# A change to a kernel

A Trainium2 kernel in Tile. Each change is traced through the code before it is run; then its result is given, and at the end why.

## The inputs

From the reference program:

~~~python
D_MODEL = 2048
BATCH = 1
SEQ = 256
DEPTH = 2
HEAD_DIM = 128
N_HEADS_TOTAL = D_MODEL // HEAD_DIM
N_FOX = N_HEADS_TOTAL // 2
N_DIFF = N_HEADS_TOTAL - N_FOX
FOX_WIDTH = N_FOX * HEAD_DIM
DIFF_WIDTH = N_DIFF * HEAD_DIM
MIX_WIDTH = FOX_WIDTH + DIFF_WIDTH
DIFF_QK_DIM = HEAD_DIM // 2
D_FF = 4 * D_MODEL
ROPE_THETA = 500000.0
ROT_DIM = DIFF_QK_DIM // 4
BLOCK_Q = 128
ALPHA = (2.0 * DEPTH) ** 0.25
BETA = (8.0 * DEPTH) ** -0.25
LN_EPS = 1e-5
RMS_EPS = 1e-5
ADA_SCALE = 0.5
_SIZES = [FOX_WIDTH, FOX_WIDTH, FOX_WIDTH, N_FOX, DIFF_WIDTH, DIFF_WIDTH, DIFF_WIDTH]
IN_COLS = sum(_SIZES)
_SPLITS = [int(v) for v in np.cumsum(_SIZES)[:-1]]
kernel_name = "hybrid_fox_diffattn_deepnorm_adaln"
_drawn_inputs = setup_inputs
def setup_inputs(seed: int = 0) -> dict:
    key = jax.random.key(seed)
    ks = jax.random.split(key, 20)
    f32 = jnp.float32
    x = jax.random.normal(ks[0], (BATCH, SEQ, D_MODEL), f32)
    c = jax.random.normal(ks[1], (BATCH, D_MODEL), f32)
    positions = jnp.broadcast_to(jnp.arange(SEQ, dtype=jnp.int32)[None, :], (BATCH, SEQ))
    w_ada = jax.random.normal(ks[2], (DEPTH, D_MODEL, 6 * D_MODEL), f32) * (ADA_SCALE * D_MODEL ** -0.5)
    b_ada = jax.random.normal(ks[3], (DEPTH, 6 * D_MODEL), f32) * 0.02
    col_scale = jnp.concatenate([
        jnp.ones((2 * FOX_WIDTH,), f32), jnp.full((FOX_WIDTH,), BETA, f32),
        jnp.ones((N_FOX + 2 * DIFF_WIDTH,), f32), jnp.full((DIFF_WIDTH,), BETA, f32)])
    w_in = jax.random.normal(ks[4], (DEPTH, D_MODEL, IN_COLS), f32) * (D_MODEL ** -0.5) * col_scale
    b_f = 2.0 + 0.5 * jax.random.normal(ks[5], (DEPTH, N_FOX), f32)
    lambda_q1 = jax.random.normal(ks[6], (DEPTH, DIFF_QK_DIM), f32) * 0.1
    lambda_k1 = jax.random.normal(ks[7], (DEPTH, DIFF_QK_DIM), f32) * 0.1
    lambda_q2 = jax.random.normal(ks[8], (DEPTH, DIFF_QK_DIM), f32) * 0.1
    lambda_k2 = jax.random.normal(ks[9], (DEPTH, DIFF_QK_DIM), f32) * 0.1
    subln_g = 1.0 + 0.02 * jax.random.normal(ks[10], (DEPTH, HEAD_DIM), f32)
    w_o = jax.random.normal(ks[11], (DEPTH, MIX_WIDTH, D_MODEL), f32) * (MIX_WIDTH ** -0.5) * BETA
    ln1_g = 1.0 + 0.02 * jax.random.normal(ks[12], (DEPTH, D_MODEL), f32)
    ln1_b = 0.02 * jax.random.normal(ks[13], (DEPTH, D_MODEL), f32)
    w_up = jax.random.normal(ks[14], (DEPTH, D_MODEL, D_FF), f32) * (D_MODEL ** -0.5)
    w_down = jax.random.normal(ks[15], (DEPTH, D_FF, D_MODEL), f32) * (D_FF ** -0.5) * BETA
    ln2_g = 1.0 + 0.02 * jax.random.normal(ks[16], (DEPTH, D_MODEL), f32)
    ln2_b = 0.02 * jax.random.normal(ks[17], (DEPTH, D_MODEL), f32)
    return {"x": x, "c": c, "positions": positions, "w_ada": w_ada, "b_ada": b_ada,
            "w_in": w_in, "b_f": b_f, "lambda_q1": lambda_q1, "lambda_k1": lambda_k1,
            "lambda_q2": lambda_q2, "lambda_k2": lambda_k2, "subln_g": subln_g,
            "w_o": w_o, "ln1_g": ln1_g, "ln1_b": ln1_b, "w_up": w_up, "w_down": w_down,
            "ln2_g": ln2_g, "ln2_b": ln2_b}
def setup_inputs(seed=0):
    import zlib
    import numpy as np
    out = dict(_drawn_inputs(seed))
    spreads = {}
    factors = {'b_f': 198.592,
     'lambda_q1': 39.584,
     'lambda_k1': 4.29,
     'lambda_q2': 7.972,
     'lambda_k2': 4.619,
     'subln_g': 8.0}
    for name, (base, spread) in spreads.items():
        noise = np.random.default_rng([zlib.crc32(name.encode()), seed]).standard_normal(out[name].shape)
        drawn = base * np.exp(spread * noise) if base else spread * noise
        out[name] = __import__('jax').numpy.asarray(drawn.astype(out[name].dtype))
    for name, factor in factors.items():
        out[name] = (out[name] * factor).astype(out[name].dtype)
    return out
~~~

## The kernel

This version passes the check below.

~~~python
import math
from contextlib import ExitStack
import numpy as np
import concourse.bass as bass
import concourse.tile as tile
from concourse import mybir
from concourse.masks import make_identity
from concourse._compat import with_exitstack
F32 = mybir.dt.float32
F32R = mybir.dt.float32r
I32 = mybir.dt.int32
AF = mybir.ActivationFunctionType
ALU = mybir.AluOpType
PSUM = bass.MemoryType.PSUM
P = 128
D = 2048
S = 256
NT = S // P
KT = D // P
DEPTH = 2
HD = 128
NF = 8
ND = 8
FW = NF * HD
DFF = 4 * D
GRP = 2048
ROT = 16
HALF = ROT // 2
THETA = 500000.0
ALPHA = (2.0 * DEPTH) ** 0.25
LN_EPS = 1e-5
RMS_EPS = 1e-5
BIG = 1e30
CW = 512
OFF_FQ, OFF_FK, OFF_FV = 0, FW, 2 * FW
OFF_FF = 3 * FW
OFF_DQ = OFF_FF
OFF_DK = OFF_DQ + FW
OFF_DV = OFF_DK + FW
RAW_BUFS = 7
W_BUFS = 3
G_BUFS = 10
E1_BUFS = 8
E2_BUFS = 5
PASSES = [(0, 4), (4, 8), (8, 12), (12, 16)]
SKIP = 2
AHEAD = 10
TAIL = (8, 12)
OTAIL = 8
HOLDS = {(0, 3): 6, (1, 0): 12, (1, 3): 12}
LEAD = 8
WAIT = ((50, 0), (40, 40))
GAP = 2
LATER = 2
PREP = 3
FSTART = 3
STEP = ((2, 2), (2, 2))
RATES = ((0.8, 0.8, 1.0, 0.6, 1.2), (1.1, 0.53, 0.64, 0.25))
def lambda_init(layer):
    return 0.8 - 0.6 * math.exp(-0.3 * layer)
def short(v, bits):
    m, e = math.frexp(v)
    return math.ldexp(float(round(m * 2**bits)), e - bits)
@with_exitstack
def decoder(ctx: ExitStack, tc: tile.TileContext, x, c, positions, w_ada_T, w_ada_G, b_ada, w_in, w_f, b_f,
            lambda_q1, lambda_k1, lambda_q2, lambda_k2, subln_g, w_o, ln1_g, ln1_b, w_up, w_down,
            ln2_g, ln2_b, out):
    nc = tc.nc
    const = ctx.enter_context(tc.tile_pool(name="const", bufs=1))
    big = ctx.enter_context(tc.tile_pool(name="big", bufs=1))
    wp = ctx.enter_context(tc.tile_pool(name="wp", bufs=1))
    gp = ctx.enter_context(tc.tile_pool(name="gp", bufs=1))
    sm = ctx.enter_context(tc.tile_pool(name="sm", bufs=2))
    psum = ctx.enter_context(tc.tile_pool(name="psum", bufs=4, space=PSUM))
    def bank():
        return psum.tile([P, 512], F32, tag="bank", name="bank", bufs=4)
    def mm():
        return psum.tile([P, 512], F32, tag="mm", name="mm", bufs=4)
    def g4(shape, name, dtype=F32):
        return gp.tile(shape, dtype, tag="g4", name=name, bufs=G_BUFS)
    def e1(shape, name, dtype=F32):
        return sm.tile(shape, dtype, tag="e1", name=name, bufs=E1_BUFS)
    def e2(shape, name):
        return sm.tile(shape, F32, tag="e2", name=name, bufs=E2_BUFS)
    crow = e1([KT, P], "crow")
    nc.sync.dma_start(crow, c.rearrange("b (a p) -> (b a) p", p=P))
    ident = const.tile([P, P], F32, name="ident")
    make_identity(nc, ident)
    pc = bank()
    nc.tensor.transpose(pc[:, 0:KT], crow, ident[0:KT, 0:KT])
    cact = const.tile([P, KT], F32, name="cact")
    nc.scalar.activation(cact, pc[:, 0:KT], AF.Silu)
    xacc = big.tile([P, NT, D], F32, name="xacc")
    one = const.tile([P, 1], F32, name="one")
    nc.vector.memset(one, 1.0)
    ones_r = const.tile([P, P], F32R, name="ones_r")
    nc.vector.memset(ones_r.bitcast(F32), 1.0)
    badaT = []
    def bias_T(l):
        r1 = e1([96, P], "r1")
        nc.sync.dma_start(r1, b_ada[l].rearrange("(a p) -> a p", p=P))
        pv = bank()
        nc.tensor.transpose(pv[:, 0:96], r1, ident[0:96, 0:96])
        bT = const.tile([P, 96], F32, name=f"badaT{l}")
        nc.vector.tensor_copy(bT, pv[:, 0:96])
        badaT.append(bT)
    def split_w(raw, a, b, into=None):
        if into is None:
            wh = wp.tile([P, a, b], F32R, tag="wh", name="wh", bufs=W_BUFS)
            wl = wp.tile([P, a, b], F32R, tag="wl", name="wl", bufs=W_BUFS)
        else:
            wh, wl = into
        nc.scalar.copy(wh, raw)
        nc.vector.tensor_sub(wl, raw, wh.bitcast(F32))
        return wh, wl
    def wload(src, a, b, into=None):
        raw = wp.tile([P, a, b], F32, tag="raw", name="raw", bufs=RAW_BUFS)
        nc.sync.dma_start(raw, src)
        return split_w(raw, a, b, into)
    def ada_add(acc, raw, kt, fresh):
        k = cact[:, kt:kt + 1]
        if fresh:
            nc.vector.tensor_scalar(acc, raw, k, None, ALU.mult)
        else:
            nc.vector.scalar_tensor_tensor(acc, raw, k, acc, ALU.mult, ALU.add)
    def ada_T(l, vec, kt0):
        acc = gp.tile([P, 2, CW], F32, tag="acc", name="acc", bufs=1)
        for kt in range(KT):
            raw = wp.tile([P, 2, CW], F32, tag="raw", name="rawa", bufs=RAW_BUFS)
            nc.sync.dma_start(raw, w_ada_T[l, vec // 3, kt0 // 4, kt])
            ada_add(acc, raw, kt, kt == 0)
            if kt < KT - 1:
                yield 1
        def finish():
            pss = []
            for i in range(2):
                ps = bank()
                for f in range(4):
                    nc.tensor.transpose(ps[:, f * P:(f + 1) * P], acc[:, i, f * P:(f + 1) * P], ident)
                pss.append(ps)
            yield
            for i, ps in enumerate(pss):
                red = sm.tile([P, 4], F32, tag="red", name="red")
                nc.vector.reduce_sum(red, ps.rearrange("p (f k) -> p f k", f=4), axis=mybir.AxisListType.X)
                s0 = (vec + i) * KT + kt0
                nc.vector.scalar_tensor_tensor(modT[l, vec + i][:, kt0:kt0 + 4], red, float(i),
                                               badaT[l][:, s0:s0 + 4], ALU.add, ALU.add)
        pending[(l, vec, kt0)] = [0, finish()]
        yield 1
    def ada_G(l, vec):
        gates[l, vec] = []
        for half in range(2):
            c0 = vec * D + half * 1024
            acc = gp.tile([P, 1024], F32, tag="acc", name="acc", bufs=1)
            nc.gpsimd.memset(acc, 0.0)
            nc.sync.dma_start(acc[0:1, :], b_ada[l:l + 1, c0:c0 + 1024])
            for kt in range(KT):
                raw = wp.tile([P, 1024], F32, tag="raw", name="rawa", bufs=RAW_BUFS)
                nc.sync.dma_start(raw, w_ada_G[l, vec // 3, half, kt])
                ada_add(acc, raw, kt, False)
                if kt < KT - 1:
                    yield 1
            hi, lo = split_w(acc.unsqueeze(1), 1, 1024)
            g = g4([P, 1024], f"gate{l}_{vec}_{half}")
            gates[l, vec].append(g)
            def finish(g=g, hi=hi, lo=lo):
                for q in range(2):
                    qs = slice(q * CW, (q + 1) * CW)
                    ps = bank()
                    nc.tensor.matmul(ps, lhsT=ones_r, rhs=hi[:, 0, qs], start=True, stop=False)
                    nc.tensor.matmul(ps, lhsT=ones_r, rhs=lo[:, 0, qs], start=False, stop=True)
                    nc.scalar.activation(g[:, qs], ps, AF.Identity, bias=one)
                yield
            pending[(l, vec, "gate", half)] = [0, finish()]
            yield 1
    modT = {}
    gates = {}
    ready = set()
    pending = {}
    side = []
    rate = [0.0, 0.0]
    later = []
    hold = [0]
    nop = lambda: None
    def want_mod(l, vec, kts=range(0, KT, 4)):
        for v in (vec, vec + 1):
            if (l, v) not in modT:
                modT[l, v] = const.tile([P, KT], F32, name=f"mod{l}_{v}")
        return [ada_T(l, vec, kt0) for kt0 in kts]
    def side_rate(per_block):
        rate[0] = per_block
    def settle(*keys):
        for k in list(keys or pending):
            while k in pending and (keys or pending[k][0] <= count[0]):
                if next(pending[k][1], keys) is keys:
                    del pending[k]
                    ready.add(k)
                elif not keys:
                    pending[k][0] = count[0] + LATER
                    break
    def side_pop():
        settle()
        try:
            return next(side[0])
        except StopIteration:
            side.pop(0)
            return 0
    def side_step():
        rate[1] += rate[0]
        while rate[1] >= 1.0 and side:
            rate[1] -= side_pop()
        if not side:
            rate[1] = 0.0
    def side_flush():
        while side:
            side_pop()
        settle(*pending)
    def gate_part(key, half):
        side_until(key + ("gate", half))
        return gates[key][half]
    def side_until(*keys):
        while True:
            settle(*keys)
            if all(k in ready for k in keys):
                break
            side_pop()
    tasks = []
    count = [0]
    def spawn(gen, after=0):
        tasks.append([count[0] + after, gen])
    def run_tasks(now=None):
        for t in list(tasks):
            if t[0] <= count[0] or now:
                try:
                    t[0] = count[0] + next(t[1])
                except StopIteration:
                    tasks.remove(t)
    def finish_tasks():
        while tasks:
            run_tasks(True)
    def block(src, a, b, into=None, quiet=False):
        count[0] += 1
        run_tasks()
        settle()
        if hold[0] > 0:
            hold[0] -= 1
        elif not quiet:
            side_step()
        if later:
            later.pop(0)()
        return wload(src, a, b, into)
    def mm3(o, hi, lo, wh, wl, start, stop):
        nc.tensor.matmul(o, lhsT=hi, rhs=wh, start=start, stop=False)
        nc.tensor.matmul(o, lhsT=hi, rhs=wl, start=False, stop=False)
        nc.tensor.matmul(o, lhsT=lo, rhs=wh, start=False, stop=stop)
    def proj(po, lhs, wrows, c0, kt0, kt1, first=True, last=True):
        for kb in range(kt0, kt1, 2):
            wh, wl = block(wrows(kb, c0), 2, CW)
            need_h(kb + AHEAD)
            for j in range(2):
                kt = kb + j
                for t in range(NT):
                    mm3(po[t], lhs(kt, 0, t), lhs(kt, 1, t), wh[:, j, :], wl[:, j, :],
                        first and kt == kt0, last and kt == kt1 - 1)
    def proj_T(po, hT, wrows, c0, kt0, kt1, first=True, last=True):
        for kb in range(kt0, kt1, 2):
            wh, wl = block(wrows(kb, c0), 2, CW)
            need_h(kb + AHEAD)
            for j in range(2):
                kt = kb + j
                for f in range(4):
                    cs = slice(f * P, (f + 1) * P)
                    o = po[f // 2][:, (f % 2) * S:(f % 2 + 1) * S]
                    nc.tensor.matmul(o, lhsT=wh[:, j, cs], rhs=hT[:, kt, 0, :],
                                     start=first and kt == kt0 and f % 2 == 0, stop=False)
                    nc.tensor.matmul(o, lhsT=wh[:, j, cs], rhs=hT[:, kt, 1, :], start=False, stop=False)
                    nc.tensor.matmul(o, lhsT=wl[:, j, cs], rhs=hT[:, kt, 0, :], start=False,
                                     stop=last and kt == kt1 - 1 and f % 2 == 1)
    def proj_tail(po, lhs, wrows, c0, kt0, kt1, done):
        room = big.tile([P, 4, 2, 2, CW], F32R, tag="hT", name="room")
        ws = []
        for i, kb in enumerate(range(kt0, kt1, 2)):
            ws.append(block(wrows(kb, c0), 2, CW, (room[:, i, 0], room[:, i, 1]) if i < 4 else None))
        for t in range(NT):
            for kt in range(kt0, kt1):
                wh, wl = ws[(kt - kt0) // 2]
                j = (kt - kt0) % 2
                mm3(po[t], lhs(kt, 0, t), lhs(kt, 1, t), wh[:, j, :], wl[:, j, :], False, kt == kt1 - 1)
            done(t)
    def blocks_of(w, first=0):
        return lambda kb, c0: w[c0 // CW, (first + kb) // 2]
    mask = const.tile([P, 2, P], F32, name="mask")
    tri = const.tile([P, 2, P], F32, name="tri")
    sel = const.tile([P, NF], F32, name="sel")
    FL = const.tile([P, S], F32R, name="FL")
    FG = const.tile([P, S], F32, name="FG")
    rowc = const.tile([4 * NF, 5], F32, name="rowc")
    mhalf = const.tile([P, 2], F32, name="mhalf")
    sinT = const.tile([P, NT, HALF], F32, name="sinT")
    cosT = const.tile([P, NT, HALF], F32, name="cosT")
    neglam = const.tile([P, DEPTH], F32, name="neglam")
    subg = const.tile([P, DEPTH], F32, name="subg")
    bfb = const.tile([P, DEPTH, NF], F32, name="bfb")
    lnT = const.tile([P, 4, DEPTH, KT], F32, name="lnT")
    def masks():
        nc.gpsimd.memset(mhalf, -0.5)
        nc.gpsimd.memset(mask, 0.0)
        nc.gpsimd.affine_select(out=mask[:, 1, :], in_=mask[:, 1, :], compare_op=ALU.is_ge, fill=BIG,
                                base=0, pattern=[[-1, P]], channel_multiplier=1)
        nc.gpsimd.memset(tri, 1.0)
        nc.gpsimd.affine_select(out=tri[:, 0, :], in_=tri[:, 0, :], compare_op=ALU.is_ge, fill=0.0,
                                base=0, pattern=[[1, P]], channel_multiplier=-1)
        nc.gpsimd.memset(sel, 0.0)
        nc.gpsimd.memset(FL.bitcast(F32), 0.0)
        nc.gpsimd.memset(FG, 0.0)
        for i in range(4):
            nc.gpsimd.affine_select(out=sel, in_=sel, compare_op=ALU.not_equal, fill=1.0, base=-NF * i,
                                    pattern=[[-1, NF]], channel_multiplier=1)
        nc.gpsimd.memset(rowc, 1.0)
        for i in range(4):
            for base, sign in ((-NF * i, 1), (NF * (i + 1) - 1, -1)):
                nc.gpsimd.affine_select(out=rowc[:, i:i + 1], in_=rowc[:, i:i + 1], compare_op=ALU.is_ge,
                                        fill=0.0, base=base, pattern=[[0, 1]], channel_multiplier=sign)
        nc.gpsimd.affine_select(out=rowc[:, 4:5], in_=rowc[:, 4:5], compare_op=ALU.is_ge, fill=0.0,
                                base=-2 * NF, pattern=[[0, 1]], channel_multiplier=1)
    def constants():
        pos_i = const.tile([P, NT], I32, name="pos_i")
        nc.sync.dma_start(pos_i, positions[0].rearrange("(t p) -> p t", p=P))
        yield
        pos_f = const.tile([P, NT], F32, name="pos_f")
        nc.vector.tensor_copy(pos_f, pos_i)
        inv_freq = np.float32(THETA) ** (-np.arange(0, ROT, 2, dtype=np.float32) / np.float32(ROT))
        shp = [P, NT, HALF]
        ang = const.tile(shp, F32, name="ang")
        for i in range(HALF):
            nc.vector.tensor_scalar(ang[:, :, i], pos_f, float(inv_freq[i]), None, ALU.mult)
        RND = 1.5 * 2.0**23
        turn = const.tile(shp, F32, name="turn")
        nc.vector.tensor_scalar(turn, ang, 1.0 / (2 * math.pi), None, ALU.mult)
        nc.vector.tensor_scalar(turn, turn, RND, None, ALU.add)
        nc.vector.tensor_scalar(turn, turn, -RND, None, ALU.add)
        th = const.tile(shp, F32, name="th")
        nc.vector.tensor_scalar(th, turn, RND * 2.0**11, None, ALU.add)
        nc.vector.tensor_scalar(th, th, -RND * 2.0**11, None, ALU.add)
        tl = const.tile(shp, F32, name="tl")
        nc.vector.tensor_sub(tl, turn, th)
        c1 = short(2 * math.pi, 11)
        c2 = short(2 * math.pi - c1, 11)
        c3 = 2 * math.pi - c1 - c2
        for part, coef in ((th, c1), (tl, c1), (th, c2), (tl, c2), (turn, c3)):
            nc.vector.scalar_tensor_tensor(ang, part, -coef, ang, ALU.mult, ALU.add)
        PI_IN = 3.1415925
        nc.vector.tensor_scalar(ang, ang, PI_IN, -PI_IN, ALU.min, ALU.max)
        nc.scalar.activation(sinT, ang, AF.Sin)
        nc.scalar.activation(cosT, ang, AF.Sin, scale=0.5)
        nc.vector.tensor_mul(cosT, cosT, cosT)
        nc.vector.tensor_scalar(cosT, cosT, -2.0, 1.0, ALU.mult, ALU.add)
        r2 = e1([P, P], "r2")
        for i, v in enumerate((ln1_g, ln1_b, ln2_g, ln2_b)):
            nc.sync.dma_start(r2[i * 32:(i + 1) * 32], v.rearrange("l (a p) -> (l a) p", p=P))
            yield
        pv = bank()
        nc.tensor.transpose(pv[:, 0:P], r2, ident)
        nc.vector.tensor_copy(lnT, pv[:, 0:P].rearrange("p (v l a) -> p v l a", v=4, l=DEPTH))
        nc.sync.dma_start(bfb, b_f.rearrange("(o l) n -> o l n", o=1).broadcast_to([P, DEPTH, NF]))
        yield
        nc.sync.dma_start(subg, subln_g.rearrange("l p -> p l"))
        yield
        dots = const.tile([P, 2, DEPTH], F32, name="dots")
        for i, (a, b) in enumerate(((lambda_q1, lambda_k1), (lambda_q2, lambda_k2))):
            ta = e1([P, DEPTH, 64], "ta")
            tb = e1([P, DEPTH, 64], "tb")
            for dst, v in ((ta, a), (tb, b)):
                nc.sync.dma_start(dst, v.rearrange("(o l) n -> o l n", o=1).broadcast_to([P, DEPTH, 64]))
                yield
            nc.vector.tensor_mul(ta, ta, tb)
            nc.vector.reduce_sum(dots[:, i, :], ta, axis=mybir.AxisListType.X)
        ex = const.tile([P, 2, DEPTH], F32, name="ex")
        nc.scalar.activation(ex, dots, AF.Exp)
        nc.vector.tensor_sub(neglam, ex[:, 1, :], ex[:, 0, :])
        for l in range(DEPTH):
            nc.vector.tensor_scalar(neglam[:, l:l + 1], neglam[:, l:l + 1], -lambda_init(l), None, ALU.add)
            nc.vector.tensor_scalar(subg[:, l:l + 1], subg[:, l:l + 1], 1.0 - lambda_init(l), None, ALU.mult)
        bias_T(1)
    h_steps = [None, KT, KT]
    def need_h(upto):
        while h_steps[1] < min(upto, h_steps[2]):
            h_steps[1] = next(h_steps[0])
    turned = {}
    def turn(k2):
        pt = bank().rearrange("p (a s) -> p a s", a=2)
        for j in range(2):
            for t in range(NT):
                nc.tensor.transpose(pt[:, j, t * P:(t + 1) * P],
                                    xacc[:, t, (k2 + j) * P:(k2 + j + 1) * P], ident)
        return pt
    def make_h(hT, A, B, kt0, kt1, coef=None):
        for k2 in range(kt0, kt1, 2):
            if coef is not None and k2 % 4 == 0:
                coef(k2)
            pt = turned.pop(k2) if k2 in turned else turn(k2)
            h32 = e2([P, 2, S], "h32")
            for j in range(2):
                kt = k2 + j
                nc.scalar.activation(h32[:, j, :], pt[:, j, :], AF.Identity,
                                     bias=B[:, kt:kt + 1], scale=A[:, kt:kt + 1])
            nc.vector.tensor_copy(hT[:, k2:k2 + 2, 0, :], h32)
            nc.vector.tensor_sub(hT[:, k2:k2 + 2, 1, :], h32, hT[:, k2:k2 + 2, 0, :].bitcast(F32))
            yield k2 + 2
    def add_gated(po, key, ch, stats, last, tiles=range(NT)):
        g = gate_part(key, ch // 2)[:, (ch % 2) * CW:(ch % 2 + 1) * CW]
        cs = slice(ch * CW, (ch + 1) * CW)
        for t in tiles:
            tmp = e2([P, CW], "tmp")
            nc.vector.tensor_mul(tmp, po[t], g)
            nc.vector.tensor_add(xacc[:, t, cs], xacc[:, t, cs], tmp)
            if last:
                nc.vector.bn_stats(stats[:, t, ch, :], xacc[:, t, cs])
    def row_stats(stats, t):
        mv = sm.tile([P, 2], F32, tag="mv", name="mv")
        nc.vector.bn_aggr(mv, stats[:, t])
        ve = sm.tile([P, 1], F32, tag="ve", name="ve")
        nc.vector.tensor_scalar(ve, mv[:, 1:2], LN_EPS, None, ALU.add)
        rs = sm.tile([P, 1], F32, tag="rs", name="rs")
        nc.gpsimd.tensor_tensor(rs, ve, mhalf[:, 0:1], ALU.pow)
        return mv[:, 0:1], rs
    def normalize(t, q, mean, rs):
        xs = xacc[:, t, q * CW:(q + 1) * CW]
        nc.vector.tensor_scalar(xs, xs, mean, rs, ALU.subtract, ALU.mult)
    def norm_first(stats):
        ms = row_stats(stats, 0)
        for q in range(4):
            normalize(0, q, *ms)
    def norm_h(stats, A, B, coef, key, end=KT):
        ms = [None] + [row_stats(stats, t) for t in range(1, NT)]
        hT = big.tile([P, KT, 2, S], F32R, tag="hT", name="hT")
        def steps():
            for q in range(4):
                for t in range(1, NT):
                    normalize(t, q, *ms[t])
                yield from make_h(hT, A, B, q * 4, q * 4 + 4, coef)
        h_steps[:] = [steps(), 0, end]
        hold[0] = HOLDS[key]
        need_h(AHEAD)
        return hT
    def affine_later(g, b):
        def piece(ch):
            cs = slice(ch * CW, (ch + 1) * CW)
            gb = e2([P, CW], "gb")
            nc.sync.dma_start(gb, g[:, cs].broadcast_to([P, CW]))
            bb = e2([P, CW], "bb")
            nc.sync.dma_start(bb, b[:, cs].broadcast_to([P, CW]))
            for t in range(NT):
                xs = xacc[:, t, cs]
                nc.vector.scalar_tensor_tensor(xs, xs, ALPHA, gb, ALU.mult, ALU.mult)
                nc.vector.scalar_tensor_tensor(xs, bb, ALPHA, xs, ALU.mult, ALU.add)
        pieces = [lambda ch=ch: piece(ch) for ch in range(4)]
        return pieces
    def do_later(pieces, wait=4, every=2):
        later.extend([nop] * wait)
        for p in pieces:
            later.extend([p] + [nop] * every)
    def final_rows():
        res = []
        for ch in range(4):
            cs = slice(ch * CW, (ch + 1) * CW)
            gb = g4([P, 2, CW], "gbf")
            nc.sync.dma_start(gb[:, 0, :], ln2_g[DEPTH - 1:DEPTH, cs].broadcast_to([P, CW]))
            nc.sync.dma_start(gb[:, 1, :], ln2_b[DEPTH - 1:DEPTH, cs].broadcast_to([P, CW]))
            res.append(gb)
        return res
    def final(stats, t, gbs):
        mean, rs = row_stats(stats, t)
        for ch in range(4):
            cs = slice(ch * CW, (ch + 1) * CW)
            xs = xacc[:, t, cs]
            nc.vector.scalar_tensor_tensor(xs, xs, mean, gbs[ch][:, 0, :], ALU.subtract, ALU.mult)
            nc.vector.scalar_tensor_tensor(xs, xs, rs, gbs[ch][:, 1, :], ALU.mult, ALU.add)
            nc.sync.dma_start(out[0, t * P:(t + 1) * P, cs], xs)
    def split_out(dst, kt, src):
        nc.scalar.copy(dst[:, kt, 0, :], src)
        nc.vector.tensor_sub(dst[:, kt, 1, :], src, dst[:, kt, 0, :].bitcast(F32))
    def heads_T(raw, name):
        oT = g4([P, 4, S], name)
        for h2 in range(0, 4, 2):
            pt = bank().rearrange("p (a s) -> p a s", a=2)
            for j in range(2):
                for t in range(NT):
                    nc.tensor.transpose(pt[:, j, t * P:(t + 1) * P],
                                        raw[:, t, (h2 + j) * HD:(h2 + j + 1) * HD], ident)
            nc.scalar.copy(oT[:, h2:h2 + 2, :], pt)
        return oT
    def softmax_rows(ps, qt):
        nk = (qt + 1) * P
        m = mask[:, 1, :] if qt == 0 else mask.rearrange("p a k -> p (a k)")
        s = e1([P, S], "s")[:, 0:nk]
        mn = sm.tile([P, 1], F32, tag="mn", name="mn", bufs=4)
        nc.vector.tensor_tensor_reduce(s, ps, m, 1.0, 3.0e38, ALU.add, ALU.min, mn)
        su = sm.tile([P, 1], F32, tag="su", name="su", bufs=4)
        nc.scalar.activation(s, s, AF.Exp, bias=mn, scale=-1.0, accum_out=su)
        rs = sm.tile([P, 1], F32, tag="rs4", name="rs", bufs=4)
        nc.vector.reciprocal(rs, su)
        return s, rs
    def probs_T(p0, p1):
        pt = bank()
        nc.tensor.transpose(pt[:, 0:P], p0, ident)
        nc.tensor.transpose(pt[:, P:2 * P], p1[:, 0:P], ident)
        nc.tensor.transpose(pt[:, 2 * P:3 * P], p1[:, P:2 * P], ident)
        pT = sm.tile([P, 3 * P], F32, tag="pT", name="pT", bufs=2)
        nc.scalar.copy(pT, pt[:, 0:3 * P])
        return pT
    def fox_head(h, qT, kT, V, FR, MX):
        j = h % 4
        ps = bank().rearrange("p (a s) -> p a s", a=2)
        pr = []
        for qt in range(NT):
            nk = (qt + 1) * P
            nc.tensor.matmul(ps[:, qt, 0:nk], lhsT=qT[:, j, qt * P:(qt + 1) * P], rhs=kT[:, j, 0:nk],
                             start=qt == 0, stop=False)
        for qt in range(NT):
            nk = (qt + 1) * P
            nc.tensor.matmul(ps[:, qt, 0:nk], lhsT=FL[:, qt * P:(qt + 1) * P], rhs=FR[:, j, 0:nk],
                             start=False, stop=qt == NT - 1)
        for qt in range(NT):
            p, rs = softmax_rows(ps[:, qt, 0:(qt + 1) * P], qt)
            nc.scalar.mul(p, p, rs)
            pr.append(p)
        yield GAP
        pT = probs_T(*pr)
        yield GAP
        po = bank()
        v = V[h // 4][:, :, (h % 4) * HD:(h % 4 + 1) * HD]
        nc.tensor.matmul(po[:, 0:S], lhsT=v[:, 0, :], rhs=pT[:, 0:S], start=True, stop=False)
        nc.tensor.matmul(po[:, P:S], lhsT=v[:, 1, :], rhs=pT[:, S:S + P], start=False, stop=True)
        split_out(MX, h, po[:, 0:S])
    def diff_head(l, h, qT, kT, V, MX):
        j = h % 4
        pss = [bank().rearrange("p (a s) -> p a s", a=2) for _ in range(2)]
        for qt in range(NT):
            nk = (qt + 1) * P
            for cc in range(2):
                rr = slice(cc * 64, cc * 64 + 64)
                nc.tensor.matmul(pss[cc][:, qt, 0:nk], lhsT=qT[rr, j, qt * P:(qt + 1) * P],
                                 rhs=kT[rr, j, 0:nk], start=True, stop=True)
        pr = []
        for qt in range(NT):
            nk = (qt + 1) * P
            p1, r1 = softmax_rows(pss[1][:, qt, 0:nk], qt)
            nc.vector.tensor_mul(r1, r1, neglam[:, l:l + 1])
            nc.scalar.mul(p1, p1, r1)
            p0, r0 = softmax_rows(pss[0][:, qt, 0:nk], qt)
            nc.vector.scalar_tensor_tensor(p0, p0, r0, p1, ALU.mult, ALU.add)
            pr.append(p0)
        yield GAP
        pT = probs_T(*pr)
        yield GAP
        po = bank()
        v = V[h // 4][:, :, (h % 4) * HD:(h % 4 + 1) * HD]
        nc.tensor.matmul(po[:, 0:P], lhsT=pT[:, 0:P], rhs=v[:, 0, :], start=True, stop=True)
        nc.tensor.matmul(po[:, P:S], lhsT=pT[:, P:S], rhs=v[:, 0, :], start=True, stop=False)
        nc.tensor.matmul(po[:, P:S], lhsT=pT[:, S:S + P], rhs=v[:, 1, :], start=False, stop=True)
        ms = sm.tile([P, NT], F32, tag="ms", name="ms")
        o = e1([P, NT, HD], "o")
        for qt in range(NT):
            nc.scalar.activation(o[:, qt, :], po[:, qt * P:(qt + 1) * P], AF.Square, accum_out=ms[:, qt:qt + 1])
        nc.vector.tensor_scalar(ms, ms, 1.0 / HD, RMS_EPS, ALU.mult, ALU.add)
        ri = sm.tile([P, NT], F32, tag="ri", name="ri")
        nc.gpsimd.tensor_tensor(ri, ms, mhalf, ALU.pow)
        for qt in range(NT):
            nc.scalar.mul(o[:, qt, :], po[:, qt * P:(qt + 1) * P], ri[:, qt:qt + 1])
        yield GAP
        pt = bank()
        for qt in range(NT):
            nc.tensor.transpose(pt[:, qt * P:(qt + 1) * P], o[:, qt, :], ident)
        nc.scalar.mul(MX[:, h, 0, :], pt[:, 0:S], subg[:, l:l + 1])
        nc.vector.scalar_tensor_tensor(MX[:, h, 1, :], pt[:, 0:S], subg[:, l:l + 1], MX[:, h, 0, :].bitcast(F32),
                                       ALU.mult, ALU.subtract)
    def rope(raw):
        v = raw.rearrange("p t (c d) -> p t c d", d=64)
        x1, x2 = v[:, :, :, 0:HALF], v[:, :, :, HALF:ROT]
        cb = cosT.unsqueeze(2).broadcast_to([P, NT, 8, HALF])
        sb = sinT.unsqueeze(2).broadcast_to([P, NT, 8, HALF])
        t = [e1([P, NT, 8, HALF], f"rope{i}") for i in range(4)]
        nc.vector.tensor_mul(t[0], x1, cb)
        nc.vector.tensor_mul(t[1], x2, sb)
        nc.vector.tensor_mul(t[2], x2, cb)
        nc.vector.tensor_mul(t[3], x1, sb)
        nc.vector.tensor_sub(x1, t[0], t[1])
        nc.vector.tensor_add(x2, t[2], t[3])
    def forget(l, hT):
        raw = wp.tile([P, KT, NF], F32, tag="raw", name="fraw", bufs=RAW_BUFS)
        nc.sync.dma_start(raw, w_f[l])
        wf = wp.tile([P, KT, 2 * NF], F32R, tag="wh", name="wf", bufs=W_BUFS)
        nc.scalar.copy(wf[:, :, 0:NF], raw)
        nc.vector.tensor_sub(wf[:, :, NF:2 * NF], raw, wf[:, :, 0:NF].bitcast(F32))
        pw = bank()
        for kt in range(KT):
            nc.tensor.matmul(pw[0:2 * NF], lhsT=wf[:, kt, :], rhs=hT[:, kt].rearrange("p a s -> p (a s)"),
                             start=kt == 0, stop=kt == KT - 1)
        zr = e2([2 * NF, 2, S], "zr")
        nc.scalar.copy(zr, pw[0:2 * NF].rearrange("p (a s) -> p a s", a=2))
        yield 1
        pf = bank()
        for t in range(NT):
            for a in range(2):
                nc.tensor.matmul(pf[:, t * NF:(t + 1) * NF], lhsT=zr[:, a, t * P:(t + 1) * P],
                                 rhs=sel[0:2 * NF, :], start=a == 0, stop=a == 1)
        shp = [P, NT, NF]
        z = sm.tile(shp, F32, tag="fz", name="z", bufs=1)
        nc.vector.tensor_add(z, pf[:, 0:NT * NF].rearrange("p (t n) -> p t n", t=NT),
                             bfb[:, l, :].unsqueeze(1).broadcast_to(shp))
        e = sm.tile(shp, F32, tag="fe", name="e", bufs=1)
        u = sm.tile(shp, F32, tag="fu", name="u", bufs=1)
        nc.vector.scalar_tensor_tensor(e, z, -1.0, z, ALU.mult, ALU.min)
        nc.scalar.activation(e, e, AF.Exp)
        nc.vector.tensor_scalar(u, e, 1.0, None, ALU.add)
        lf = sm.tile([P, NT, 4, NF], F32, tag="fl", name="lf", bufs=1)
        nc.scalar.activation(lf[:, :, 0, :], u, AF.Ln)
        nc.vector.tensor_scalar(u, u, -1.0, None, ALU.add)
        nc.vector.tensor_sub(e, e, u)
        nc.vector.tensor_add(e, e, lf[:, :, 0, :])
        nc.vector.tensor_scalar(z, z, 0.0, None, ALU.min)
        for i in range(4):
            nc.vector.tensor_sub(lf[:, :, i, :], z, e)
        R = 4 * NF
        yield 2
        pcum = bank()
        nc.tensor.matmul(pcum[0:R, 0:S], lhsT=lf[:, 0].rearrange("p a n -> p (a n)"),
                         rhs=tri.rearrange("p a k -> p (a k)"), start=True, stop=False)
        nc.tensor.matmul(pcum[0:R, P:S], lhsT=lf[:, 1].rearrange("p a n -> p (a n)"),
                         rhs=tri[:, 0, :], start=False, stop=True)
        fh = e1([R, S], "fh", F32R)
        nc.scalar.copy(fh, pcum[0:R, 0:S])
        fl = e1([R, S], "fl")
        nc.vector.tensor_sub(fl, pcum[0:R, 0:S], fh.bitcast(F32))
        tA = e1([R, S], "tA")
        nc.vector.tensor_scalar(tA, fh.bitcast(F32), rowc[:, 0:1], -1.0, ALU.mult, ALU.mult)
        tB = e1([R, S], "tB")
        nc.vector.tensor_scalar(tB, fl, rowc[:, 1:2], rowc[:, 4:5], ALU.mult, ALU.subtract)
        nc.vector.tensor_sub(FL[0:R], tA, tB)
        nc.vector.tensor_scalar(tA, fh.bitcast(F32), rowc[:, 2:3], rowc[:, 0:1], ALU.mult, ALU.add)
        nc.vector.tensor_scalar(tB, fl, rowc[:, 3:4], rowc[:, 1:2], ALU.mult, ALU.add)
        nc.vector.tensor_add(FG[0:R], tA, tB)
    def mixer(l, hT, gate_key, stats, passes, done):
        wr = blocks_of(w_in[l])
        def lhs(kt, part, t):
            return hT[:, kt, part, t * P:(t + 1) * P]
        cols = ([(f"dv{i}", OFF_DV + i * CW, None) for i in range(2)]
                + [(f"d{n}{g}", o + g * CW, s) for g in range(2)
                   for n, o, s in (("q", OFF_DQ, -float(HD // 2) ** -0.5), ("k", OFF_DK, None))]
                + [(f"fv{i}", OFF_FV + i * CW, None) for i in range(2)]
                + [(f"f{n}{g}", o + g * CW, s) for g in range(2)
                   for n, o, s in (("q", OFF_FQ, -float(HD) ** -0.5), ("k", OFF_FK, None))])
        where = {name: (c0, s) for name, c0, s in cols}
        part = {}
        early = None
        if len(passes) > 1:
            early = big.tile([P, 4, NT, CW], F32, tag="hm", name="early", bufs=2)
        def slot(name):
            if early is not None and name in ("dq0", "dk0", "dq1", "dk1"):
                return early[:, ("dq0", "dk0", "dq1", "dk1").index(name)]
            return g4([P, NT, CW], name)
        def chunk(name, kt0=None, kt1=None, hold=False):
            if kt0 is None:
                kt0, kt1 = (passes[-1][0] if name in part or name in held else 0), KT
            c0, scale = where[name]
            fresh = name not in held
            po = [mm() for _ in range(NT)] if fresh else held.pop(name)
            if name in ("fq0", "fk0", "fq1", "fk1"):
                proj_T(po, hT, wr, c0, kt0, kt1, fresh, not hold)
            else:
                proj(po, lhs, wr, c0, kt0, kt1, fresh, not hold)
            if hold:
                held[name] = po
                return None
            if name not in part:
                r = part[name] = slot(name)
                for t in range(NT):
                    if scale is None:
                        nc.scalar.copy(r[:, t, :], po[t])
                    else:
                        nc.scalar.mul(r[:, t, :], po[t], scale)
            else:
                r = part[name]
                for t in range(NT):
                    if scale is None:
                        nc.vector.tensor_add(r[:, t, :], po[t], r[:, t, :])
                    else:
                        nc.vector.scalar_tensor_tensor(r[:, t, :], po[t], scale, r[:, t, :], ALU.mult, ALU.add)
            return r
        held = {}
        names = [name for name, _, _ in cols[:len(cols) - SKIP]]
        for i, (kt0, kt1, before) in enumerate(passes):
            before()
            if i < len(passes) - 1:
                first = list(held)
                rest = [n for n in names if n not in held]
                tail = rest[-2:] if i < len(passes) - 2 else names[:2]
                for name in first + [n for n in rest if n not in tail] + tail:
                    chunk(name, kt0, kt1, name in tail)
        side_rate(RATES[l][0])
        V = [chunk(f"dv{i}") for i in range(2)]
        need_h(KT)
        spawn(forget(l, hT))
        def prep(raw, name, res):
            rope(raw)
            yield PREP
            res.append(heads_T(raw, name))
        def pair(g):
            qk = []
            for n in ("q", "k"):
                raw = chunk(f"d{n}{g}")
                spawn(prep(raw, f"d{n}T", qk))
                run_tasks()
            return qk
        def diff_later(h, qk, V):
            yield from diff_head(l, h, *qk, V, MXd)
        def fox_later(h, qk, V, FR):
            yield from fox_head(h, *qk, V, FR[0], MXf)
        def fr_later(g, res):
            FR = g4([P, 4, S], "FR", F32R)
            nc.vector.tensor_mul(FR, FG.unsqueeze(1).broadcast_to([P, 4, S]),
                                 sel[:, g * 4:g * 4 + 4].unsqueeze(2).broadcast_to([P, 4, S]))
            res.append(FR)
            yield 0
        MXd = MXf = None
        for g in range(2):
            qk = pair(g)
            if g == 0:
                MXd = big.tile([P, 8, 2, S], F32R, tag="hm", name="MXd", bufs=2)
            side_rate(RATES[l][1])
            for i in range(4):
                spawn(diff_later(g * 4 + i, qk, V), PREP + 1 + i * STEP[0][g])
        V = [chunk(f"fv{i}") for i in range(2)]
        for g in range(2):
            FR = []
            qk = [chunk(f"f{n}{g}").rearrange("p t (h s) -> p (t h) s", h=2) for n in ("q", "k")]
            spawn(fr_later(g, FR))
            if g == 0:
                MXf = big.tile([P, 8, 2, S], F32R, tag="hm", name="MXf", bufs=2)
            for i in range(4):
                spawn(fox_later(g * 4 + i, qk, V, FR), FSTART + i * STEP[1][g])
        def lhs_o(kt, part, t):
            return (MXf if kt < 8 else MXd)[:, kt % 8, part, t * P:(t + 1) * P]
        side_rate(RATES[l][2])
        wo = blocks_of(w_o[l])
        def finish(ch, po, t):
            add_gated(po, gate_key, ch, stats, True, [t])
            done(t)
        for chs in ((0, 1), (2,), (3,)):
            pos = [[mm() for _ in range(NT)] for _ in chs]
            final_ch = chs == (3,)
            for kt0 in (8, 0):
                if kt0 == 0:
                    finish_tasks()
                for ch, po in zip(chs, pos):
                    end = kt0 + 8 - (OTAIL if final_ch and kt0 == 0 else 0)
                    proj(po, lhs_o, wo, ch * CW, kt0, end, kt0 == 8, kt0 == 0 and not final_ch)
            if final_ch:
                proj_tail(pos[0], lhs_o, wo, 3 * CW, 8 - OTAIL, 8, lambda t: finish(3, pos[0], t))
            else:
                for ch, po in zip(chs, pos):
                    add_gated(po, gate_key, ch, stats, True)
    def mlp(l, hT, gate_key, stats, done, halves, pieces):
        wu = blocks_of(w_up[l])
        def up(c0, kt0, kt1):
            pu = [mm(), mm(), bank(), bank()]
            for kb in range(kt0, kt1, 2):
                wh, wl = block(wu(kb, c0), 2, CW)
                need_h(kb + AHEAD)
                for j in range(2):
                    kt = kb + j
                    for f in range(4):
                        cs = slice(f * P, (f + 1) * P)
                        nc.tensor.matmul(pu[f], lhsT=wh[:, j, cs], rhs=hT[:, kt].rearrange("p a s -> p (a s)"),
                                         start=kt == kt0, stop=False)
                        nc.tensor.matmul(pu[f][:, 0:S], lhsT=wl[:, j, cs], rhs=hT[:, kt, 0, :],
                                         start=False, stop=kt == kt1 - 1)
            return pu
        def up_narrow(c0, kt0, kt1):
            pu = [mm() for _ in range(2)]
            proj_T(pu, hT, wu, c0, kt0, kt1)
            return [p.rearrange("p (f s) -> p f s", f=2) for p in pu]
        def up_out(pu, Hs, fs, part=None):
            for f2 in range(0, 4, 2):
                t2 = e2([P, 2, S], "t2")
                if part is None:
                    for i in range(2):
                        nc.scalar.copy(t2[:, i, :], pu[f2 + i][:, S:2 * S])
                        nc.vector.tensor_add(t2[:, i, :], pu[f2 + i][:, 0:S], t2[:, i, :])
                else:
                    nc.vector.tensor_add(t2, pu[f2 // 2], part[:, f2:f2 + 2, :])
                nc.scalar.activation(t2, t2, AF.Relu)
                nc.scalar.activation(t2, t2, AF.Square)
                H = Hs[fs // 2]
                f0 = (fs % 2) * 4 + f2
                nc.scalar.copy(H[:, f0:f0 + 2, 0, :], t2)
                nc.vector.tensor_sub(H[:, f0:f0 + 2, 1, :], t2, H[:, f0:f0 + 2, 0, :].bitcast(F32))
        ysum = []
        parts = {}
        NG = DFF // GRP
        for g in range(NG):
            Hs = [big.tile([P, 8, 2, S], F32R, tag="hm", name="Hs", bufs=2) for _ in range(2)]
            sets = range(GRP // CW)
            if g == 0 and halves is not None:
                for fs in range(LEAD):
                    part = g4([P, 4, S], "part")
                    for i, p in enumerate(up_narrow(fs * CW, 0, 8)):
                        nc.scalar.copy(part[:, 2 * i:2 * i + 2, :], p)
                    parts[fs] = part
                halves()
                side_rate(RATES[l][3])
                do_later(pieces, WAIT[1][0])
            elif g == 0:
                do_later(pieces, WAIT[1][1])
            if g == NG - 1:
                for ch in range(4):
                    for t in range(NT):
                        later.extend([nop, lambda ch=ch, t=t: add_gated(
                            {t: ysum[ch][:, t, :]}, gate_key, ch, stats, False, [t]), nop])
            for fs in sets:
                c0 = g * GRP + fs * CW
                early = parts.pop(c0 // CW, None)
                up_out(up(c0, 0, KT) if early is None else up_narrow(c0, 8, KT), Hs, fs, early)
            def lhs(kt, part, t):
                return Hs[kt // 8][:, kt % 8, part, t * P:(t + 1) * P]
            wd = blocks_of(w_down[l], g * GRP // P)
            last = g == NG - 1
            for ch in range(4):
                po = [mm() for _ in range(NT)]
                tail = last and ch == 3
                proj(po, lhs, wd, ch * CW, 0, KT - TAIL[l] if tail else KT, True, not tail)
                if tail:
                    def finish(t):
                        add_gated(po, gate_key, ch, stats, True, [t])
                        done(t)
                    proj_tail(po, lhs, wd, ch * CW, KT - TAIL[l], KT, finish)
                elif last:
                    add_gated(po, gate_key, ch, stats, True)
                elif g == 0:
                    y = g4([P, NT, CW], "ysum")
                    for t in range(NT):
                        nc.scalar.copy(y[:, t, :], po[t])
                    ysum.append(y)
                else:
                    for t in range(NT):
                        nc.vector.tensor_add(ysum[ch][:, t, :], po[t], ysum[ch][:, t, :])
    def coeffs(l, vec, ln):
        ll, i = ln
        g, b = lnT[:, i, ll, :], lnT[:, i + 1, ll, :]
        A = sm.tile([P, KT], F32, tag="A", name="A")
        B = sm.tile([P, KT], F32, tag="B", name="B")
        def coef(k0):
            side_until((l, vec, k0))
            ks = slice(k0, k0 + 4)
            nc.vector.tensor_mul(A[:, ks], g[:, ks], modT[l, vec + 1][:, ks])
            nc.vector.tensor_mul(B[:, ks], b[:, ks], modT[l, vec + 1][:, ks])
            nc.vector.tensor_add(B[:, ks], B[:, ks], modT[l, vec][:, ks])
        return A, B, coef, (l, vec)
    def new_stats():
        return sm.tile([P, NT, 4, 6], F32, tag="stats", name="stats")
    hT = big.tile([P, KT, 2, S], F32R, tag="hT", name="hT")
    def x_rows(a, b):
        for t in range(NT):
            nc.sync.dma_start(xacc[:, t, a * P:b * P], x[0, t * P:(t + 1) * P, a * P:b * P])
        yield (b - a) / 4
    def alpha_x(t, a, b):
        nc.scalar.mul(xacc[:, t, a * P:b * P], xacc[:, t, a * P:b * P], ALPHA)
    def first_pass(i):
        a, b = PASSES[i]
        if i == 0:
            side.extend(want_mod(0, 0, [a]))
            for _ in range(3):
                side_pop()
            for _ in x_rows(a, b):
                pass
            bias_T(0)
            masks()
            for k2 in range(a, b, 2):
                turned[k2] = turn(k2)
        side_flush()
        h_steps[:] = [make_h(hT, modT[0, 1], modT[0, 0], a, b), a, b]
        need_h(a + AHEAD)
        for t in range(NT):
            later.extend([nop, nop, nop, nop, lambda t=t: alpha_x(t, a, b)])
        if i == 0:
            rest = constants()
            for _ in range(12):
                later.append(lambda: next(rest, None))
        if i + 1 < len(PASSES):
            n = PASSES[i + 1]
            side.extend([x_rows(*n)] + want_mod(0, 0, [n[0]]))
            side_rate(4.5 * (n[1] - n[0]) / ((12 - SKIP) * (b - a) / 2))
        else:
            side.append(ada_G(0, 2))
            side.extend(want_mod(0, 3))
    for l in range(DEPTH):
        stats = new_stats()
        if l == 0:
            passes = [(a, b, lambda i=i: first_pass(i)) for i, (a, b) in enumerate(PASSES)]
        else:
            side.extend(want_mod(l, 3))
            hT = norm_h(old, *coeffs(l, 0, (l - 1, 2)))
            do_later(affine_later(ln2_g[l - 1:l], ln2_b[l - 1:l]), WAIT[0][0])
            passes = [(0, KT, nop)]
        mixer(l, hT, (l, 2), stats, passes, lambda t: norm_first(stats) if t == 0 else None)
        early_up = l == 0
        hT = norm_h(stats, *coeffs(l, 3, (l, 0)), 8 if early_up else KT)
        def halves():
            h_steps[2] = KT
            need_h(8 + AHEAD)
        old = new_stats()
        if l + 1 < DEPTH:
            side.extend([ada_G(l, 5)] + want_mod(l + 1, 0) + [ada_G(l + 1, 2)])
            after = lambda t: norm_first(old) if t == 0 else None
        else:
            side.append(ada_G(l, 5))
            rows = []
            def after(t):
                if t == 0:
                    rows.extend(final_rows())
                final(old, t, rows)
        side_rate(RATES[l][4 if early_up else 3])
        mlp(l, hT, (l, 5), old, after, halves if early_up else None, affine_later(ln1_g[l:l + 1], ln1_b[l:l + 1]))
_INS = ["x", "c", "positions", "w_ada_T", "w_ada_G", "b_ada", "w_in", "w_f", "b_f", "lambda_q1", "lambda_k1",
        "lambda_q2", "lambda_k2", "subln_g", "w_o", "ln1_g", "ln1_b", "w_up", "w_down", "ln2_g", "ln2_b"]
def _blocks(w):
    l, k, n = w.shape
    return w.reshape(l, k // 256, 2, P, n // CW, CW).transpose(0, 4, 1, 3, 2, 5)
def _laid_out(inputs):
    t = dict(inputs)
    a = t.pop("w_ada")
    a = a.reshape(DEPTH, KT, P, 2, 3, D)
    t["w_ada_T"] = a[:, :, :, :, 0:2].reshape(DEPTH, KT, P, 2, 2, 4, CW).transpose(0, 3, 5, 1, 2, 4, 6)
    t["w_ada_G"] = a[:, :, :, :, 2].reshape(DEPTH, KT, P, 2, 2, D // 2).transpose(0, 3, 4, 1, 2, 5)
    w = t["w_in"]
    t["w_f"] = w[:, :, OFF_FF:OFF_FF + NF].reshape(DEPTH, KT, P, NF).transpose(0, 2, 1, 3)
    t["w_in"] = _blocks(np.concatenate([w[:, :, :OFF_FF], w[:, :, OFF_FF + NF:]], axis=2))
    for name in ("w_o", "w_up", "w_down"):
        t[name] = _blocks(t[name])
    return t
def kernel(**inputs):
    import concourse.bacc as bacc
    from concourse.bass_utils import run_bass_kernel_spmd
    nc = bacc.Bacc("TRN2", target_bir_lowering=False, num_devices=1)
    arrays, args = {}, []
    inputs = _laid_out(inputs)
    for name in _INS:
        a = np.ascontiguousarray(inputs[name])
        arrays[f"in_{name}_dram"] = a
        args.append(nc.dram_tensor(f"in_{name}_dram", a.shape, mybir.dt.from_np(a.dtype),
                                   kind="ExternalInput").ap())
    args.append(nc.dram_tensor("out_0_dram", (1, S, D), F32, kind="ExternalOutput").ap())
    with tile.TileContext(nc) as tc:
        decoder(tc, *args)
    r = run_bass_kernel_spmd(nc, [arrays], core_ids=[0])
    return r.results[0]["out_0_dram"]
~~~

## The check

Each version is built for the chip and then run in the instruction-level simulator with its race detector on. The run must end, and the outputs must be finite and agree with the reference within bounds. A version can fail by a data race, a semaphore race, a deadlock, NaN or inf, wrong values, a read of memory that it has not written, or a refusal by the build. The simulator fills memory that was never written with NaN and refuses most reads of bytes that still belong to an earlier tile. Tile gives a tile its slot at its first write; tiles of one tag take their slots in the order in which the code first writes them, while other ready work may be reordered; a deadlock over slots is found when the kernel is built.

## Change 1, to the kernel above

~~~diff
--- before.py
+++ after.py
@@ -1,5 +1,5 @@
 import math
-from contextlib import ExitStack
+from contextlib import ExitStack, nullcontext
 import numpy as np
 import concourse.bass as bass
 import concourse.tile as tile
@@ -514,12 +514,11 @@
         ps = bank().rearrange("p (a s) -> p a s", a=2)
         pr = []
         for qt in range(NT):
-            nk = (qt + 1) * P
-            nc.tensor.matmul(ps[:, qt, 0:nk], lhsT=qT[:, j, qt * P:(qt + 1) * P], rhs=kT[:, j, 0:nk],
+            nc.tensor.matmul(ps[:, qt, :], lhsT=FL[:, qt * P:(qt + 1) * P], rhs=FR[:, j, :],
                              start=qt == 0, stop=False)
         for qt in range(NT):
             nk = (qt + 1) * P
-            nc.tensor.matmul(ps[:, qt, 0:nk], lhsT=FL[:, qt * P:(qt + 1) * P], rhs=FR[:, j, 0:nk],
+            nc.tensor.matmul(ps[:, qt, 0:nk], lhsT=qT[:, j, qt * P:(qt + 1) * P], rhs=kT[:, j, 0:nk],
                              start=False, stop=qt == NT - 1)
         for qt in range(NT):
             p, rs = softmax_rows(ps[:, qt, 0:(qt + 1) * P], qt)
@@ -536,12 +535,14 @@
     def diff_head(l, h, qT, kT, V, MX):
         j = h % 4
         pss = [bank().rearrange("p (a s) -> p a s", a=2) for _ in range(2)]
+        ins = None
         for qt in range(NT):
             nk = (qt + 1) * P
-            for cc in range(2):
+            for cc in (1, 0):
                 rr = slice(cc * 64, cc * 64 + 64)
-                nc.tensor.matmul(pss[cc][:, qt, 0:nk], lhsT=qT[rr, j, qt * P:(qt + 1) * P],
-                                 rhs=kT[rr, j, 0:nk], start=True, stop=True)
+                with nullcontext() if ins is None else tc.issue_after(ins):
+                    ins = nc.tensor.matmul(pss[cc][:, qt, 0:nk], lhsT=qT[rr, j, qt * P:(qt + 1) * P],
+                                           rhs=kT[rr, j, 0:nk], start=True, stop=True).ins
         pr = []
         for qt in range(NT):
             nk = (qt + 1) * P
~~~

### Trace

1. The hunks, in order.
- Import: adds `nullcontext`; no buffer.
- `fox_head`: the two matmul loops change places. `FL`×`FR` now comes first, carries `start=qt == 0`, and is widened from `0:nk` to all 256 columns. `qT`×`kT` comes second at `0:nk` with `start=False`. Touches `ps` (tag "bank"), `FL`, `FR` and `qT`, `kT` (tag "g4").
- `diff_head`: `cc` runs `(1, 0)`, and each score matmul after the first is traced under `tc.issue_after(ins)`. Touches `pss[0]`, `pss[1]` (tag "bank", `bufs=4`), partitions 0:64 and 64:128 of `qT`, `kT`.

2. The written-bits in `fox_head`. `ps` is `[128, 2, 256]` fp32, 2048 bytes per partition, one bank. The Trainium skill, "PSUM — Partial Sum Buffer", states that a first matmul clears the bits over the whole bank on the quadrants it writes, and that a later one adds where the bit is set and overwrites where it is clear. The page warns that a mistake here gives wrong numbers with no error, so the four matmuls are run by hand; all have 128 output partitions.
- M1, qt=0: columns 0:256, `start=True`. Bits of 0:512 cleared, 0:256 written and set.
- M2, qt=1: columns 256:512, `start=False`. Bits clear, so it overwrites and sets them.
- M3, qt=0, nk=128: columns 0:128, bits set, adds q·k.
- M4, qt=1, nk=256: columns 256:512, bits set, adds q·k, `stop=True`.

Could a second start wipe a partial sum? `start=qt == 0` is true for M1 only, and the second loop has `start=False`. The Trainium skill, "TensorE: Matmul & The Clock Gate", states that matmuls start and end in program order, and M3 and M4 write the same bytes as M1 and M2, so Tile's write tracking keeps those pairs in order. M2 writes other columns than M1 but belongs to the same tile and group and is traced after it. Each read column ends as bias plus score.

3. The widened columns. M1 now writes 128:256 of the bank, which hold the bias term alone. Does anything read them? `softmax_rows(ps[:, qt, 0:(qt + 1) * P], qt)` reads 0:128 and 256:512. The extra columns are never consumed.

4. The widened read `FR[:, j, :]` at qt=0. Who writes columns 128:256? `fr_later` writes all of `[P, 4, S]` by `nc.vector.tensor_mul(FR, FG..., sel...)`. `FG` is zeroed by `nc.gpsimd.memset(FG, 0.0)` with rows 0:32 filled by `tensor_add(FG[0:R], tA, tB)`; `FL` is zeroed and filled the same way. `fr_later` is spawned with delay 0 and the heads with `FSTART + i * STEP`, at least 3, so `FR[0]` exists when the head is traced. Shapes: lhsT `[128, 128]` F32R, rhs `[128, 256]` F32R, output 256 fp32 columns inside one bank, the same shape as the qt=1 instruction. All bytes are written, finite and legal.

5. Does the swapped order of addition move the values? `b_f` is about 198.6 × (2 ± 0.5·n), so `z` is typically some hundreds above zero. Then `e = exp(-|z|)` is 0, `u` is 1, `Ln` gives about 0, `min(z, 0)` is 0, and the cumulative bias is close to 0. A negative `b_f` needs a four-sigma draw among 16 values. Even then each element is the sum of the same two matmul results, and the other order could change no more than the rounding. The masked upper triangle still receives `BIG` from `mask` in `softmax_rows`. No change in values beyond rounding follows.

6. Slot timing in `fox_head`. The first write of `ps` now needs `FL` and `FR` rather than `qT`, `kT`. Could the bank slot be taken early and block another tile? The head is traced at the same point, so its place among the first writes of tag "bank" is unchanged. The producers of `qT`, `kT` are `proj_T` into tag "mm" and `nc.scalar.copy`/`mul` in `chunk` (in layer 0's later passes `nc.vector.tensor_add`/`scalar_tensor_tensor` for `fk0`/`fq0`), traced earlier and using no "bank" tile. `FR` needs `forget`'s `pw`, `pf`, `pcum`, spawned before the `dq0` chunk and first written earlier. A held `ps` therefore waits on nothing that needs a later bank slot.

7. The score matmuls of `diff_head`, by hand.
- D1: `pss[1]` 0:128, rows 64:128.
- D2: `pss[0]` 0:128, rows 0:64.
- D3: `pss[1]` 256:512, rows 64:128.
- D4: `pss[0]` 256:512, rows 0:64.

Each has `start=True, stop=True`. D3 clears the bits of its bank but not the data D1 left in 0:128, and nothing accumulates afterwards; D4 and D2 likewise. `rr` and `pss[cc]` are both indexed by `cc`, so `p1` still gets `neglam` and the second half of the head dimension.

8. Bank conflict across row tiles? The Trainium skill, "PSUM — Partial Sum Buffer", warns that two row tiles must not write one bank at once. D1 and D3 (row tile 64) write only `pss[1]`; D2 and D4 (row tile 0) write only `pss[0]`. These are two live tiles, each `[P, 512]` fp32, hence two banks. A recycled slot is handed over only after the earlier tile's last reader, on VectorE or ScalarE, has finished, which follows that tile's matmuls. The VectorE read of `pss[1][:, 0, 0:128]` is traced after all four matmuls, and Tile serialises two engines on one bank of a tile, so it waits for D3.

9. Slot order of `pss`. `tile()` is called for `pss[0]` first, but the slot is given at the first write, so `pss[1]` now takes a slot before `pss[0]`. Can holding one and waiting for the other cycle? There are 4 slots. `pss[0]` needs one of the earlier bank tiles released. The earlier ones are `pt` and `po` of other heads, `heads_T`, `forget`, and `ada_T`'s pair of `ps` held across one `yield`. The head still needs two slots at the same point of the trace, with the same earlier holders, and both tiles' readers are traced before `yield GAP`. `softmax_rows(pss[1]...)` is the first reader, which matches the new order. The demand on the tag is the same count at the same place.

10. The edges from `tc.issue_after`. They are D2→D1, D3→D2, D4→D3, all on TensorE, each pointing to an instruction traced earlier. D3 now queues behind D2, which waits for the slot of `pss[0]`. Before the change the release of either tile already came late: the first softmax read followed the matmuls of its bank, and the `s` tiles of tag "e1" alternate between the two banks in written order. A chain that follows trace order adds no backward edge. `ins = None` resets per head, so D1 uses `nullcontext()`. The definition of `.ins` on the matmul's return value is not printed.

11. Space and removed waits. No SBUF or PSUM tile is added, and no instruction is removed, only moved; no wait leaves with a block.

12. Weighing. No fault is certain on any schedule. The riskiest access is M2, which writes 256:512 with `start=False` into a recycled bank; it is closed by M1's `start=qt == 0`, which clears the whole bank. Next comes the reversed first write of `pss`, closed by the unchanged slot count in step 9. The remaining risk lies in the builder's handling of `.ins` and in a changed schedule. The version is expected to pass.

Verdict before the run: it passes the check (chance of passing: 85 in 100).

### Result

The version passed the check. It also gave the right result on a Trainium2 chip.

## Why change 1 passed

A near version failed with a data race:

~~~text
PsumBankConflict: PSUM bank conflict (core 0): PE WRITE(bank_2266) and the earlier PE WRITE(bank_2266) both use PSUM bank 2, partitions 0-31, and nothing orders them: the earlier instruction is PE instruction #1104 and engine PE is only synchronized with PE instructions through #1088. PSUM collision: two Tensor Engine matmuls from different row tiles (stationary operands at SBUF partitions 64 and 0, tiling mode 64x128) write the same PSUM bank quadrant (partitions 0-127 and 0-127) without ordering. The PE array runs different row tiles of one tiling mode concurrently; on trn2 this is NRT error 1004 (PSUM_COLLISION) at 4 or more fp32 columns per matmul and silently wrong sums at 1-2 columns.
[cut]
~~~

From that version to this one (the hunks that bear on the fault; 2 others are left out):

~~~diff
--- before.py
+++ after.py
@@ -535,18 +535,20 @@
     def diff_head(l, h, qT, kT, V, MX):
         j = h % 4
-        pss = [bank() for _ in range(2)]
-        sc = {}
-        for qt, cc in ((0, 0), (0, 1), (1, 0), (1, 1)):
+        pss = [bank().rearrange("p (a s) -> p a s", a=2) for _ in range(2)]
+        ins = None
+        for qt in range(NT):
             nk = (qt + 1) * P
-            rr = slice(cc * 64, cc * 64 + 64)
-            sc[cc, qt] = pss[(cc + qt) % 2][:, qt * P:qt * P + nk]
-            nc.tensor.matmul(sc[cc, qt], lhsT=qT[rr, j, qt * P:(qt + 1) * P], rhs=kT[rr, j, 0:nk],
-                             start=qt == 0, stop=qt == 1)
+            for cc in (1, 0):
+                rr = slice(cc * 64, cc * 64 + 64)
+                with nullcontext() if ins is None else tc.issue_after(ins):
+                    ins = nc.tensor.matmul(pss[cc][:, qt, 0:nk], lhsT=qT[rr, j, qt * P:(qt + 1) * P],
+                                           rhs=kT[rr, j, 0:nk], start=True, stop=True).ins
         pr = []
         for qt in range(NT):
-            p1, r1 = softmax_rows(sc[1, qt], qt)
+            nk = (qt + 1) * P
+            p1, r1 = softmax_rows(pss[1][:, qt, 0:nk], qt)
             nc.vector.tensor_mul(r1, r1, neglam[:, l:l + 1])
             nc.scalar.mul(p1, p1, r1)
-            p0, r0 = softmax_rows(sc[0, qt], qt)
+            p0, r0 = softmax_rows(pss[0][:, qt, 0:nk], qt)
             nc.vector.scalar_tensor_tensor(p0, p0, r0, p1, ALU.mult, ALU.add)
             pr.append(p0)
~~~

The weakest place is the four score matmuls of `diff_head`. `rr = slice(cc * 64, cc * 64 + 64)` puts the stationary operand at partition 0 or 64, so they run as two row tiles. The deciding rule is in the Trainium skill, "PSUM — Partial Sum Buffer": different row tiles must not write one bank at once. The near version's message states the same rule.

Here the output is `pss[cc][:, qt, 0:nk]`, indexed by the same `cc` as `rr`. Row tile 64 writes only `pss[1]` and row tile 0 only `pss[0]`. These are two live `[P, 512]` fp32 tiles, hence two banks. The kernel before the change was protected by the same indexing.

The near version wrote `pss[(cc + qt) % 2]`. For (qt, cc), `pss[0]` received (0,0) and (1,1), and `pss[1]` received (0,1) and (1,0). Each bank took both row tiles. The message names `bank_2266` twice, operands at partitions 64 and 0, and nothing ordering them; the pair is likely the two writes of one `pss` tile.

The `tc.issue_after` chain adds queue-order edges only. Whether it alone would cure the crossed indexing is not run.

In `fox_head`, the single `start=qt == 0` clears the bank's written-bits, so columns 256:512 are overwritten before q·k is added. The chip run also gave the right result.

The trace in hindsight. Step 8 decided it: row tile 64 writes only `pss[1]` and row tile 0 only `pss[0]`, the very indexing the near version broke. Step 2 closed the written-bits.

Step 6 is false in "spawned before the `dq0` chunk" taken of the kernel as a whole. In layer 0 the early passes already call `chunk` for `dq0`; `forget` is spawned only before that chunk's last call. Its banks are still first written before any fox head.

Step 10 noted that `.ins` is not printed; the build accepted it. Step 9's list of earlier holders is incomplete: it leaves out, among others, the score tiles of earlier heads and the `ps` of `ada_G`'s `finish`, which also come from `bank()`. Steps 9 and 10 argued the slots without counting the holders. The pass settles both doubts: no deadlock was found.

To carry over. When matmuls whose stationary operands start at different partition offsets (here 0 and 64) are reordered or given new outputs, list the PSUM tile each one writes and check that no tile receives both row tiles.
